# A change to a kernel

A Trainium2 kernel in Tile. Each change is traced through the code before it is run; then its result is given, and at the end why.

## The inputs

From the reference program:

~~~python
D_MODEL = 1024
BATCH = 1
SEQ = 1024
DEPTH = 2
DEC_BATCH = 1
DEC_SEQ = 32
PAST_LEN = 512
CHUNK = 64
Q_BLOCK = 128
MLA_HEADS = 4
MLA_NOPE = 64
MLA_ROPE = 32
MLA_V = 64
MLA_Q_LORA = 384
MLA_KV_LORA = 256
ROPE_THETA = 10000.0
GDN_HEADS = 4
GDN_DK = 128
GDN_DV = 128
CONV_W = 4
FOX_HEADS = 4
FOX_HD = 64
FOX_BIAS_INIT = 3.0
N_MEM = 256
MEM_HEADS = 4
MEM_HD = 128
D_FF = 4 * D_MODEL
ALPHA = (2 * DEPTH) ** 0.25
BETA = (8 * DEPTH) ** -0.25
LN_EPS = 1e-5
RMS_EPS = 1e-6
GDN_QK = GDN_HEADS * GDN_DK
GDN_V = GDN_HEADS * GDN_DV
GDN_CONV_DIM = 2 * GDN_QK + GDN_V
FOX_W = FOX_HEADS * FOX_HD
MLA_W = MLA_HEADS * MLA_V
MIX_WIDTH = MLA_W + GDN_V + FOX_W
MEM_W = MEM_HEADS * MEM_HD
IN_SPLITS = (MLA_Q_LORA, MLA_KV_LORA + MLA_ROPE, GDN_QK, GDN_QK, GDN_V, GDN_V, GDN_HEADS, GDN_HEADS,
             FOX_W, FOX_W, FOX_W, FOX_HEADS)
IN_DIM = sum(IN_SPLITS)
kernel_name = 'hybrid_streaming_encoder_step'
~~~

The reference program's inputs, by name, type and shape:

~~~text
x_prompt: float32 [1, 1024, 1024]
x_sample: float32 [1, 32, 1024]
cache_mla_ckv: float32 [2, 1, 512, 256]
cache_mla_kpe: float32 [2, 1, 512, 32]
cache_fox_k: float32 [2, 1, 512, 4, 64]
cache_fox_v: float32 [2, 1, 512, 4, 64]
cache_fox_logf: float32 [2, 1, 512, 4]
state_gdn: float32 [2, 1, 4, 128, 128]
state_gdn_conv: float32 [2, 1, 3, 1536]
cache_mem_k: float32 [2, 1, 256, 4, 128]
cache_mem_v: float32 [2, 1, 256, 4, 128]
mem_prompt: float32 [1, 256, 1024]
ln_in_g: float32 [1024]
ln_in_b: float32 [1024]
w_in: float32 [2, 1024, 3500]
qa_g: float32 [2, 384]
kva_g: float32 [2, 256]
w_uq: float32 [2, 384, 384]
w_ukv: float32 [2, 256, 512]
gdn_conv_w: float32 [2, 4, 1536]
gdn_a_log: float32 [2, 4]
gdn_dt_bias: float32 [2, 4]
gdn_norm_g: float32 [2, 128]
fox_bf: float32 [2, 4]
w_out: float32 [2, 1024, 1024]
w_xq: float32 [2, 1024, 512]
w_mk: float32 [2, 1024, 512]
w_mv: float32 [2, 1024, 512]
w_xo: float32 [2, 512, 1024]
w_ff1: float32 [2, 1024, 4096]
w_ff2: float32 [2, 4096, 1024]
ln_g: float32 [2, 3, 1024]
ln_b: float32 [2, 3, 1024]
~~~

## The kernel

This version passes the check below. Parts that the changes do not touch are left out, as marked.

~~~python
import math
from contextlib import ExitStack
import numpy as np
import concourse.bass as bass
import concourse.tile as tile
from concourse import mybir
F32 = mybir.dt.float32
F32R = mybir.dt.float32r
BF16 = mybir.dt.bfloat16
AF = mybir.ActivationFunctionType
ALU = mybir.AluOpType
AX = mybir.AxisListType
D = 1024
SEQ = 1024
NS = 32
T = SEQ + NS
# ... lines 17 to 21 left out
ROW = 1062
H = 4
NT = SEQ // 128
# ... lines 25 to 30 left out
    for _ in a:
        for _ in range(n):
            next(b, None)
    for _ in b:
        pass
class Net:
    def __init__(self, ctx, tc, I, O):
        self.tc, self.nc, self.I, self.O = tc, tc.nc, I, O
        self.sb = ctx.enter_context(tc.tile_pool(name="sb", bufs=1))
        self.pp = ctx.enter_context(tc.tile_pool(name="pp", bufs=1, space=bass.MemoryType.PSUM))
        self.dp = ctx.enter_context(tc.tile_pool(name="dp", bufs=1, space=bass.MemoryType.DRAM))
        self.n = 0
        self.last_pv = []
        self.nsc = 0
        self.todo = None
    BUFS = dict(u=6, r=6, k=1, x=4, q=3, gq=1, m=4, ln=2, S=3, sv=1, sqk=2, ws=2)
    PSUM = dict(w=3, s=2, t=1, o=2)
    def nm(self, s):
        self.n += 1
        return f"{s}_{self.n}"
    def tl(self, tag, shape, dt=F32, name="t", bufs=None):
        return self.sb.tile(list(shape), dt, tag=tag, bufs=bufs or self.BUFS[tag], name=self.nm(name))
    def col(self, name, n, bufs=1):
        return self.sb.tile([128, n], F32, tag="c_" + name, bufs=bufs, name=self.nm(name))
    def ps(self, tag):
        return self.pp.tile([128, 512], F32, tag=tag, bufs=self.PSUM[tag], name=self.nm("ps" + tag))
    def const(self, shape, dt, name):
        return self.sb.tile(shape, dt, tag=name, bufs=1, name=name)
    def dram(self, name, shape, dt=F32):
        return self.dp.tile(shape, dt, name=self.nm(name), tag=name, bufs=2)
    def split(self, hi, lo, src, eng=None):
# ... lines 62 to 64 left out
        mm = self.nc.tensor.matmul
        mm(ps, lhs[0], rhs[0], start=first, stop=False)
        mm(ps, lhs[0], rhs[1], start=False, stop=False)
        return mm(ps, lhs[1], rhs[0], start=False, stop=last)
    def unit(self, src, cols=1024, tags="ww"):
        lo, hi = (self.tl(t, [128, 1024], F32R, name="wu", bufs=8 if t == "w" else None) for t in tags)
# ... lines 71 to 77 left out
    def rsqrt(self, out, x, eps, scale=1.0):
        self.nc.scalar.activation(out, x, AF.Ln, bias=eps, scale=scale)
        self.nc.scalar.activation(out, out, AF.Exp, scale=-0.5)
# ... lines 81 to 90 left out
        self.ident = self.cst[:, C_ID:C_ID + 128]
# ... lines 92 to 108 left out
        self.ones = self.const([128, 128], F32, "ones")
# ... lines 110 to 114 left out
        self.eps6 = self.const([128, 1], F32, "eps6")
        nc.vector.memset(self.eps6, 1e-6)
    def layer_norm(self, Y, g, b, X, c, dst, pe=""):
        nc = self.nc
        c0 = c * CW
# ... lines 120 to 145 left out
        rs = self.tl("q", [128, CW], name="lnr")
# ... lines 147 to 160 left out
    def new_y(self, src, fill=True):
# ... lines 162 to 170 left out
    def proj(self, W, rhs, nk, evict, chunks=range(NCH), order=None):
# ... lines 172 to 182 left out
        nc.scalar.activation(t, y, AF.Exp, scale=-1.0)
        nc.scalar.activation(t, t, AF.Ln, bias=1.0)
        nc.scalar.activation(t, t, AF.Exp, scale=-1.0)
# ... lines 186 to 188 left out
        S = lambda name, n=36: self.col(name, n)
        pt = self.ps("t")
# ... lines 191 to 204 left out
        nc.scalar.activation(e, ab, AF.Exp, scale=-1.0)
# ... lines 206 to 214 left out
        beta = S("beta")
# ... lines 216 to 240 left out
        eG, eGL, dk = S("eG"), S("eGL"), S("dk")
# ... lines 242 to 245 left out
        pr = self.ps("t")
# ... lines 247 to 252 left out
    def gdn_proj(self, l, h, X, more=(), park=False):
# ... lines 254 to 302 left out
        W = self.k3(self.unit(I["w_in"][l, 4 * h + 3]), 8)
# ... lines 304 to 311 left out
        out = self.tl("u", [128, 4, ROW], name="qkvz")
        for j, n in enumerate((1059, 1059, 1059, T)):
            nc.gpsimd.dma_start(out[:, j, :n], far[j, :, :n])
# ... lines 315 to 343 stand in the diff
            m = 15 - j
            nc.vector.tensor_mul(pr[:, :, :m], L[:, j:j + 1, j + 1:].to_broadcast([128, 8, m]),
                                 W[:, :, j:j + 1].to_broadcast([128, 8, m]))
            nc.vector.tensor_add(W[:, :, j + 1:], W[:, :, j + 1:], pr[:, :, :m])
    def level(self, Z, T, TT, R, nb, nt):
# ... lines 349 to 351 left out
        ps = lambda: self.ps("s")[:p, :32 * nt].rearrange("p (t n) -> p t n", t=nt)
        pq = ps()
        for b, t in bs:
            nc.tensor.matmul(pq[b, t], Z[b, t], T[b, t], start=True, stop=True)
        nc.vector.tensor_add(R, pq, self.cst[:p, None, C_EY1:C_EY1 + 32].to_broadcast([p, nt, 32]))
        py = ps()
# ... lines 358 to 364 stand in the diff
        nc.scalar.dma_start(Gb, src[None].to_broadcast([128, NT, 128]))
        for t in range(NT):
            nc.vector.scalar_tensor_tensor(Gb[:, t], Gb[:, t], gt["G"][:, t, h:h + 1], self.Mg, ALU.subtract, ALU.min)
        nc.scalar.activation(Gb, Gb, AF.Exp)
        Nt = self.tl("r", [128, NT, 128], name="Nt")
        for t in range(0, NT, 2):
            pa = self.ps("s").rearrange("p (t a n) -> p t a n", t=2, a=2)
            for i in range(2):
# ... lines 373 to 382 stand in the diff
        v = lambda p, t=NT: p.rearrange("p (t n) -> p t n", t=t)
        W, pr, L = v(inv[:, 0:128], 8), v(inv[:, 128:256], 8), v(inv[:, 256:512], 16)
        R, TTw, T64 = v(inv[:, 0:256]), v(inv[:, 256:512]), v(inv[:, 512:1024])
        T, Z = T64[:, :, 0:32], T64[:, :, 32:64]
        TT = Nt
        dg = [(slice(32 * b, 32 * b + 32), slice(None), slice(32 * b, 32 * b + 32)) for b in range(4)]
# ... lines 389 to 406 left out
        py = self.level(Z, T, TTw, R, 4, NT)
# ... lines 408 to 411 left out
        for b in (1, 3, 0, 2):
            nc.vector.transpose(TT[dg[b]], py[32 * b:32 * b + 32])
        pq = v(self.ps("s"))
# ... lines 415 to 421 stand in the diff
            Q = T64[:, t, 0:32]
            nc.tensor.matmul(px[0:32, t, 0:32], Q[32:64], TT[32:64, t, 32:64], start=True, stop=True)
# ... lines 424 to 428 left out
        pq = v(self.ps("s"))
# ... lines 430 to 433 left out
        for t in range(NT):
            mm = nc.tensor.matmul(px[0:64, t], T64[64:128, t], TT[64:128, t, 64:128], start=True, stop=True)
# ... lines 436 to 449 left out
    def gdn_step(self, S, kT, qT, TT, Pt, kd, vs, eG, eGL, nb2, o, n, first=False):
        nc = self.nc
        m = lambda: self.tl("m", [128, 128], name="m")
        rr = m()
# ... lines 454 to 461 left out
        p2 = self.ps("o")
        nc.tensor.matmul(p2[:n, 0:128], TT, rr[:n], start=True, stop=True)
        vr = m()
# ... lines 465 to 467 left out
        p4 = self.ps("o")
# ... lines 469 to 477 left out
    def gdn_out(self, l, h, o, rq, z):
        nc = self.nc
        ss = self.col("oss", 8, 2)
        scr = self.tl("m", [128, 128], name="scr")
# ... lines 482 to 484 left out
        self.rsqrt(f, ss, self.eps6, scale=1.0 / 128)
# ... lines 486 to 488 left out
        for t in range(0, NT, 4):
# ... lines 490 to 492 left out
            for a in range(0, 512, 256):
                c0 = 128 * t + a
                b, raw = self.mix_tile("gq", 256)
                nc.vector.scalar_tensor_tensor(raw, pt[:, a:a + 256], self.par(l, P_GNG), z[:, c0:c0 + 256], ALU.mult, ALU.mult)
                self.to_mix(2 + h, slice(0, 128), c0, 256, b, raw)
    def mix_tile(self, tag, m):
        b = self.tl(tag, [128, 2, 256], F32R, name="mxs")
        return b, b[:, 1, :m].bitcast(F32)
    def to_mix(self, tl, rows, c0, m, b, raw):
        nc = self.nc
        p = slice(0, rows.stop - rows.start)
        self.split(b[p, 0, :m], b[p, 1, :m], raw[p])
        nc.gpsimd.dma_start(self.mix[tl, rows, :, c0:c0 + m], b[p, :, :m].bitcast(F32))
# ... lines 506 to 524 stand in the diff
            cs = slice(128 * t, 128 * t + 128)
            S = self.gdn_step(S, k[:, cs], q[:, cs], TT[:, t], Pt[:, t], kd[:, t], vs[:, t],
                              gt["eG"][:, t, h:h + 1], gt["eGL"][:, t, h:h + 1], nb2[:, t:t + 1], o[:, t], 128, first=t == 0)
        nc.gpsimd.dma_start(O["gdn"][l, 0, h], S)
        self.gdn_out(l, h, o, rq, z)
# ... lines 530 to 535 stand in the diff
        for h in range(H):
            nc.vector.scalar_tensor_tensor(Gb[:n, h], Gb[:n, h], gt["G"][:n, 8, h:h + 1], self.Mg[:n, :n], ALU.subtract, ALU.min)
        nc.scalar.activation(Gb[:n], Gb[:n], AF.Exp)
        pa = self.ps("t").rearrange("p (h a n) -> p h a n", h=H, a=4)
        for h in range(H):
            q, k = self.samp[:, h, 0], self.samp[:, h, 1]
# ... lines 542 to 548 stand in the diff
        at = lambda a: a[:n, None, :].to_broadcast([n, H, 32])
        nc.vector.tensor_mul(Z, Nt[:n], at(self.lev[:, 0]))
# ... lines 551 to 559 left out
    def gdn_sample_step(self, l, gt, TT, Gb):
# ... lines 561 to 563 left out
        S, vs = two("sS")
        kd, o = two("skd")
        rr, vr = two("srr")
        nc.sync.dma_start(S, I["state"][l].rearrange("h k v -> k h v"))
        hs = range(H)
# ... lines 569 to 575 stand in the diff
            for h in hs:
                nc.scalar.activation(dst[:n, h], pt[:n, h], AF.Copy, scale=sc(h))
        yield
        pk, pq = v4(self.ps("o")), v4(self.ps("o"))
# ... lines 580 to 583 left out
        for h in hs:
            nc.vector.scalar_tensor_tensor(rr[:n, h], pk[:n, h], c(gt["eG"], h), vs[:n, h], ALU.mult, ALU.subtract)
            nc.scalar.activation(o[:n, h], pq[:n, h], AF.Copy, scale=c(gt["eG"], h))
        yield
        p2 = v4(self.ps("o"))
# ... lines 589 to 595 stand in the diff
            nc.tensor.matmul(p3[:, h], kd[:n, h], vr[:n, h], start=True, stop=True)
        for h in hs:
            nc.tensor.matmul(p4[:n, h], Gb[:n, h], vr[:n, h], start=True, stop=True)
        for h in hs:
            nc.vector.scalar_tensor_tensor(S[:, h], S[:, h], gt["eGL"][:, 8, h:h + 1], p3[:, h], ALU.mult, ALU.add)
        nc.gpsimd.dma_start(O["gdn"][l, 1].rearrange("h k v -> k h v"), S)
# ... lines 602 to 610 stand in the diff
        pt = self.ps("t")
        for h in hs:
            nc.tensor.transpose(pt[:, n * h:n * h + n], o[:n, h], self.ident[:n, :n])
        b, raw = self.mix_tile("q", H * n)
        s3 = lambda a: a.rearrange("p (h n) -> p h n", h=H)
        nc.vector.scalar_tensor_tensor(s3(raw), s3(pt[:, :H * n]), self.par(l, P_GNG), z, ALU.mult, ALU.mult)
# ... lines 617 to 687 stand in the diff
        nc = self.nc
        n = NS
        s1, s2 = self.ps("w"), self.ps("w")
        for h in range(H):
            pr = slice(32 * h, 32 * h + 32)
            nc.tensor.matmul(s1[pr, :], q[:kk, h], K(h), start=True, stop=True, tile_position=(0, 32 * h))
            nc.tensor.matmul(s2[pr, 0:n], q[:kk, h], kn[:kk, h], start=True, stop=True, tile_position=(0, 32 * h))
        P = self.tl("r", [128, ROW], name="sP")
# ... lines 696 to 700 left out
        st = self.col("ssm", 8, 2)
# ... lines 702 to 710 left out
        PT = self.tl("r", [128, 5, 128], name="sPT")
# ... lines 712 to 734 left out
    def rms_chunk(self, raw, n, g):
# ... lines 736 to 744 left out
        rs = self.tl("q", [128, CW], name="rmr")
# ... lines 746 to 748 left out
    def raw_unit(self, src, cols=1024):
# ... lines 750 to 752 left out
    def mla_lora(self, l, X):
# ... lines 754 to 761 stand in the diff
        for i0, n, g, up in ((20, 3, P_QAG, self.up_q), (23, 2, P_KVG, self.up_kv)):
            if n == 3:
                U = [self.raw_unit(I["w_uq"][l, hp], 768) for hp in range(2)]
            else:
                U = self.raw_unit(I["w_ukv"][l])
            W = [self.k3(self.unit(I["w_in"][l, i0 + i]), 8) for i in range(n)]
            for c in range(NCH):
                raw = self.tl("x", [128, 3, CW], name="lora")
# ... lines 770 to 800 left out
    def up_kv(self, l, U, raw, c):
        nc, O = self.nc, self.O
        c0, n = c * CW, min(CW, SEQ - c * CW)
        nc.gpsimd.dma_start(O["ckv"][l].rearrange("(i p) t -> p i t", p=128)[:, :, c0:c0 + CW], raw[:, :2])
        wk, wv = (U[:, a:a + 512].rearrange("p (k m) -> p k m", k=2) for a in (0, 512))
        for hp in range(2):
# ... lines 807 to 817 left out
        for a, b in ((0, 128), (128, 256), (256, n), (n, CW)):
            m = b - a
            if not m:
                continue
# ... lines 822 to 833 stand in the diff
        self.mvp = self.dram("mvp", [PAST, 256])
        U = self.raw_unit(I["w_ukv"][l])
        wk, wv = (U[:, a:a + 512].rearrange("p (k m) -> p k m", k=2) for a in (0, 512))
        raw = self.tl("x", [128, 2, 512], name="ckp")
        nc.sync.dma_start(raw, I["ckv_past"][l])
        for hp in range(2):
# ... lines 840 to 854 left out
    def kpe(self, l, misc):
# ... lines 856 to 870 left out
        nc.scalar.dma_start(self.kped[:, 1], s2[64:96, :T].bitcast(F32))
# ... lines 872 to 890 stand in the diff
        return v
    def mla_head(self, h):
        A = self.tl("u", [128, 4, ROW], F32R, name="mlaA")
# ... lines 894 to 898 left out
    def mla_sample(self, l):
        nc, I = self.nc, self.I
        K = [self.tl("r", [128, 2, 512], name="mlaK") for _ in range(2)]
        for hp in range(2):
            nc.sync.dma_start(K[hp][0:64], self.mkp[hp].rearrange("(a p) n -> p a n", a=2))
            for hh in range(2):
# ... lines 905 to 914 stand in the diff
                self.mm3(ps, [a[0:96, i, q0:q0 + 128] for i in range(2)],
                         [a[0:96, 2 + i, lo:lo + w] for i in range(2)], True, not diag)
# ... lines 917 to 936 stand in the diff
                cs = slice(c * CW, (c + 1) * CW)
# ... lines 938 to 953 left out
        for t in range(NT + 1):
            n = 128 if t < NT else NS
            c0 = 128 * t
            ps = self.ps("w")
# ... lines 958 to 969 stand in the diff
        nc, I = self.nc, self.I
        f3 = gt["logf"]
# ... lines 972 to 989 left out
        pt = self.ps("t")
# ... lines 991 to 1018 left out
    def fox_sample(self, l):
        nc, I, f = self.nc, self.I, self.frd
        ld = nc.sync.dma_start
        K = [self.tl("r", [128, 2, 512], name="foxK") for _ in range(2)]
        qs, ks = (self.tl("sqk", [128, H, NS], name="fqs") for _ in range(2))
        nc.vector.memset(qs[64:66], 1.0)
        nc.vector.memset(ks[64:66], 1.0)
        for hp in range(2):
# ... lines 1027 to 1031 left out
        for x, a in enumerate((qs, ks)):
            for h in range(H):
                ld(a[0:64, h], self.fsd[2 * x + h // 2, 64 * (h % 2):64 * (h % 2) + 64])
# ... lines 1035 to 1045 stand in the diff
                qc = slice(q0, q0 + 128)
                nc.tensor.matmul(ps, a[:, 0, qc], a[:, 2, lo:lo + w], start=True, stop=False)
                nc.tensor.matmul(ps, a[0:68, 1, qc], a[0:68, 3, lo:lo + w], start=False, stop=not diag)
# ... lines 1049 to 1055 stand in the diff
            def evict(c, ps):
                y = Y[m // 4][:, m % 4, c * CW:(c + 1) * CW]
# ... lines 1058 to 1062 left out
    def pair_units(self, src):
        U = []
# ... lines 1065 to 1068 left out
    def mem_kv(self, l):
        nc, I, O = self.nc, self.I, self.O
        self.kvd[l] = self.dp.tile([128, H, 1024], F32, name=f"kvd_{l}", tag=f"kvd_{l}", bufs=1)
        M = []
# ... lines 1073 to 1112 left out
        scale = 128.0 ** -0.5
        P = self.tl("q", [128, 2, 256], name="mP")
        st = self.col("msm", 4, 4)
        mx, sm = st[:, 0:2], st[:, 2:4]
        ps = self.ps("w").rearrange("p (b n) -> p b n", b=2)
        for b in range(2):
            self.mm3(ps[:, b], [x[:, c + 128 * b:c + 128 * b + 128] for x in q], (KV[:, 0], KV[:, 1]), True, True)
        nc.vector.tensor_reduce(mx, ps, axis=AX.X, op=ALU.max)
# ... lines 1121 to 1129 left out
        pt = self.ps("s")
# ... lines 1131 to 1133 left out
        pr = self.tl("x", [128, 2, 512], F32R, name="mPT")
        nc.scalar.copy(pr[:, 0], pt)
        nc.vector.tensor_sub(pr[:, 1], pt, pr[:, 0].bitcast(F32))
        po = self.ps("o")
# ... lines 1138 to 1145 left out
        scale = 128.0 ** -0.5
        KV = self.tl("u", [128, H, 2, 256], name="KVs")
        nc.sync.dma_start(KV, I["mem_past"][l])
        ps = self.ps("w")
        for h in range(H):
            nc.tensor.matmul(ps[n * h:n * h + n, :256], qs[:, h], KV[:, h, 0], start=True, stop=True, tile_position=(0, n * h))
        P = self.tl("q", [128, 256], name="msP")
        st = self.col("ssm", 8, 2)
# ... lines 1154 to 1159 left out
        pt = self.ps("s")
        for t in range(2):
            nc.tensor.transpose(pt[:, 128 * t:128 * t + 128], P[:, 128 * t:128 * t + 128], self.ident)
        PT = self.tl("q", [128, 256], name="msPT")
        nc.scalar.copy(PT, pt[:, :256])
        yield
        po = self.ps("o")
# ... lines 1167 to 1174 left out
    def ffn(self, l, X, Y, norm):
# ... lines 1176 to 1178 left out
        for g in range(8):
# ... lines 1180 to 1203 left out
            else:
                U = self.pair_units(I["w_ff2"][l, g])
# ... lines 1206 to 1208 left out
    def layer(self, l, X, xd, last):
        nc, I, O = self.nc, self.I, self.O
# ... lines 1211 to 1217 stand in the diff
        gt = self.gates(l, misc)
        self.kpe(l, misc)
# ... lines 1220 to 1223 left out
        for h in (2, 3):
            y = self.gdn_proj(l, h, X, park=True)
            self.gdn_head(l, h, gt, y)
# ... lines 1227 to 1266 stand in the diff
        order = (2, 3, 4, 5, 0, 1, 6, 7)
        load = lambda k, cs: [nc.sync.dma_start(M[x][k // 4][:, k % 4, cs].bitcast(F32), self.mix[k, :, x, cs]) for x in range(2)]
# ... lines 1269 to 1277 left out
        X = M
# ... lines 1279 to 1282 left out
        U = [self.k3(self.unit(I["w_xq"][l, h]), 8) for h in range(H)]
        q = [[self.tl("rrrkrrrx"[4 * x + h], [128, ROW], F32R, name="xq") for x in range(2)] for h in range(H)]
        qs = self.tl("sqk", [128, H, NS], name="xqs")
# ... lines 1286 to 1301 left out
        rest = self.mem_sample(l, qs, [x[:, :, SEQ:T] for x in M])
# ... lines 1303 to 1311 left out
        X = [[M[x], self.tl("u", [128, 4, ROW], F32R, name="X")] for x in range(2)]
# ... lines 1313 to 1366 left out
    A = {k: np.asarray(v) for k, v in x.items()}
# ... lines 1368 to 1408 left out
    col = lambda a: a.reshape(-1, 128).T
# ... lines 1410 to 1437 left out
    for name, shape in _OUTS.items():
# ... lines 1439 to 1457 left out
~~~

## The check

Each version is built for the chip and then run in the instruction-level simulator with its race detector on. The run must end, and the outputs must be finite and agree with the reference within bounds. A version can fail by a data race, a semaphore race, a deadlock, NaN or inf, wrong values, a read of memory that it has not written, or a refusal by the build. The simulator fills memory that was never written with NaN and refuses most reads of bytes that still belong to an earlier tile. Tile gives a tile its slot at its first write; tiles of one tag take their slots in the order in which the code first writes them, while other ready work may be reordered; a deadlock over slots is found when the kernel is built.

## Change 1, to the kernel above

~~~diff
--- before.py
+++ after.py
@@ -315,29 +315,32 @@
         for j in range(4):
             nc.gpsimd.dma_start(self.samp[:, h, j], far[j, :, 1027:1059] if j < 3 else far[j, :, SEQ:T])
         return out
-    def gdn_scalars(self, gt, h, q, k):
-        nc = self.nc
-        S = lambda name, n=9: self.col("d" + name, n, bufs=2)
-        pss = self.ps("s")
-        ss = S("ss", 18)
-        for j, y in enumerate((q, k)):
-            sq = self.tl("r", [128, ROW], name="sq")
-            nc.scalar.activation(sq[:, :1059], y[:, :1059], AF.Square)
-            for t in range(NT + 1):
-                c, n = (128 * t, 128) if t < NT else (1027, NS)
-                nc.tensor.matmul(pss[:n, 9 * j + t:9 * j + t + 1], sq[:, c:c + n], self.ones[:, 0:1], start=True, stop=True)
-            nc.vector.memset(ss[:, 9 * j + 8:9 * j + 9], 1.0)
-            nc.vector.tensor_copy(ss[:, 9 * j:9 * j + 8], pss[:, 9 * j:9 * j + 8])
-            nc.vector.tensor_copy(ss[:NS, 9 * j + 8:9 * j + 9], pss[:NS, 9 * j + 8:9 * j + 9])
-        r = S("r", 18)
-        self.rsqrt(r, ss, self.eps6)
-        rk = r[:, 9:18]
-        irk, nb2, rq = S("irk"), S("nb2"), S("rq")
-        nc.vector.scalar_tensor_tensor(irk, ss[:, 9:18], 1e-6, rk, ALU.add, ALU.mult)
+    def gdn_norms(self, ssk, beta):
+        nc = self.nc
+        n = ssk.shape[-1]
+        rk, irk, nb2 = (self.col(a, 8, bufs=2)[:, :n] for a in ("drk", "dirk", "dnb2"))
+        self.rsqrt(rk, ssk, self.eps6)
+        nc.vector.scalar_tensor_tensor(irk, ssk, 1e-6, rk, ALU.add, ALU.mult)
         nc.vector.tensor_mul(nb2, rk, rk)
-        nc.vector.scalar_tensor_tensor(nb2, nb2, -1.0, gt["beta"][:, :, h], ALU.mult, ALU.mult)
-        nc.vector.tensor_scalar_mul(rq, r[:, 0:9], 128.0 ** -0.5)
-        return irk, nb2, rq
+        nc.vector.scalar_tensor_tensor(nb2, nb2, -1.0, beta, ALU.mult, ALU.mult)
+        return irk, nb2
+    def gdn_rq(self, q):
+        nc = self.nc
+        sq = self.tl("r", [128, ROW], name="sq")
+        nc.scalar.activation(sq[:, :SEQ], q[:, :SEQ], AF.Square)
+        ps = self.ps("s")
+        for t in range(NT):
+            g, a = t % 4, t // 4
+            nc.tensor.matmul(ps[32 * g:32 * g + 32, 128 * a:128 * a + 128], self.ones[:, 0:32], sq[:, 128 * t:128 * t + 128],
+                             start=True, stop=True, tile_position=(0, 32 * g))
+        for a in range(2):
+            m = self.tl("m", [128, 128], name="ssq")
+            nc.scalar.copy(m, ps[:, 128 * a:128 * a + 128])
+            nc.tensor.transpose(ps[:, 256 + 128 * a:384 + 128 * a], m, self.ident)
+        rq = self.col("drq", 8, bufs=2)
+        self.rsqrt(rq, ps[:, 256:512].rearrange("p (t n) -> p t n", n=32)[:, :, 0], self.eps6)
+        nc.vector.tensor_scalar_mul(rq, rq, 128.0 ** -0.5)
+        return rq
     def substitute(self, L, W, pr):
         nc = self.nc
         for j in range(15):
@@ -358,7 +361,7 @@
         for b, t in bs:
             nc.tensor.matmul(py[b, t], TT[b, t], R[b, t], start=True, stop=True)
         return py
-    def gdn_tri(self, h, gt, q, k, nb2):
+    def gdn_tri(self, h, gt, q, k):
         nc = self.nc
         Gb = self.tl("r", [128, NT, 128], name="Gb")
         src = gt["gd"][0:32].rearrange("(t h) n -> h t n", h=H)[h]
@@ -373,10 +376,15 @@
                 cs = slice(128 * (t + i), 128 * (t + i) + 128)
                 nc.tensor.matmul(pa[:, i, 0], k[:, cs], k[:, cs], start=True, stop=True)
                 nc.tensor.matmul(pa[:, i, 1], k[:, cs], q[:, cs], start=True, stop=True)
-            for i in range(2):
-                nc.vector.scalar_tensor_tensor(Nt[:, t + i], pa[:, i, 0], nb2[:, t + i:t + i + 1], Gb[:, t + i], ALU.mult, ALU.mult)
+            nc.vector.tensor_mul(Nt[:, t:t + 2], pa[:, :, 0], Gb[:, t:t + 2])
             nc.vector.tensor_mul(Gb[:, t:t + 2], pa[:, :, 1], Gb[:, t:t + 2])
-        return Nt, Gb
+        scr = self.tl("r", [128, NT, 128], name="dg")
+        nc.vector.tensor_mul(scr, Nt, self.ident[:, None, :].to_broadcast([128, NT, 128]))
+        ssk = self.col("dssk", 8, bufs=2)
+        nc.vector.reduce_sum(ssk, scr, axis=AX.X)
+        irk, nb2 = self.gdn_norms(ssk, gt["beta"][:, :NT, h])
+        nc.vector.tensor_mul(Nt, Nt, nb2[:, :, None].to_broadcast([128, NT, 128]))
+        return Nt, Gb, irk, nb2
     def gdn_inverse(self, Nt):
         nc = self.nc
         inv = self.tl("r", [128, 1024], name="inv")
@@ -415,7 +423,7 @@
         for t in range(NT):
             nc.tensor.matmul(pq[32:64, t, 0:32], Nt[0:32, t, 32:64], T64[0:32, t, 0:32], start=True, stop=True)
             nc.tensor.matmul(pq[96:128, t, 0:32], Nt[64:96, t, 96:128], T64[64:96, t, 0:32], start=True, stop=True)
-        self.inv_act = nc.scalar.copy(T64[32:64, :, 0:32], pq[32:64, :, 0:32]).ins
+        nc.scalar.copy(T64[32:64, :, 0:32], pq[32:64, :, 0:32])
         nc.vector.tensor_copy(T64[96:128, :, 0:32], pq[96:128, :, 0:32])
         px = v(self.ps("s"))
         for t in range(NT):
@@ -506,19 +514,16 @@
     def gdn_head(self, l, h, gt, y):
         nc, O = self.nc, self.O
         q, k, v, z = (y[:, j] for j in range(4))
-        with self.tc.issue_after(self.inv_act) if h >= 2 else ExitStack():
-            irk, nb2, rq = self.gdn_scalars(gt, h, q, k)
         if h < 2:
             for j, (a, c) in enumerate(((q, 1027), (k, 1027), (v, 1027), (z, SEQ))):
                 nc.scalar.copy(self.samp[:, h, j], a[:, c:c + NS])
-        for j, a in enumerate((irk, nb2, rq)):
-            nc.scalar.copy(self.ssc[:, j, h:h + 1], a[:, 8:9])
-        Nt, Pt = self.gdn_tri(h, gt, q, k, nb2)
+        Nt, Pt, irk, nb2 = self.gdn_tri(h, gt, q, k)
         TT = self.gdn_inverse(Nt)
         cols = [128 * t for t in range(NT)]
         with self.tc.issue_after(self.last_inv):
             kd = self.token_major(self.tl("k", [128, NT, 128], name="kd"), k, cols, 128, gt["dk"][:, :, h])
             vs = self.token_major(v[:, :SEQ].rearrange("p (t n) -> p t n", t=NT), v, cols, 128, irk)
+            rq = self.gdn_rq(q)
         o = vs
         S = None
         for t in range(NT):
@@ -530,6 +535,19 @@
     def gdn_sample(self, l, gt):
         nc, I, O = self.nc, self.I, self.O
         n = NS
+        sq = self.tl("r", [128, H, 2, NS], name="ssq")
+        nc.scalar.activation(sq, self.samp[:, :, 0:2], AF.Square)
+        pss = self.ps("s")
+        for j in range(2):
+            for h in range(H):
+                nc.tensor.matmul(pss[:n, 4 * j + h:4 * j + h + 1], sq[:, h, j], self.ones[:, 0:1], start=True, stop=True)
+        ss = self.col("sssq", 8)
+        nc.vector.memset(ss, 1.0)
+        nc.vector.tensor_copy(ss[:n], pss[:n, 0:8])
+        self.irk, self.nb2 = self.gdn_norms(ss[:, 4:8], gt["beta"][:, 8])
+        self.rq = self.col("srq", 4)
+        self.rsqrt(self.rq, ss[:, 0:4], self.eps6)
+        nc.vector.tensor_scalar_mul(self.rq, self.rq, 128.0 ** -0.5)
         w = self.tl("gq", [128, 4, H, 32], name="sw")
         Gb, Nt, TT, W = (w[:, j] for j in range(4))
         nc.scalar.dma_start(Gb[:n], gt["gd"][None, 32:36, 0:n].to_broadcast([n, H, n]))
@@ -542,7 +560,7 @@
             nc.tensor.matmul(pa[:n, h, 0], k, k, start=True, stop=True)
             nc.tensor.matmul(pa[:n, h, 1], k, q, start=True, stop=True)
         for h in range(H):
-            nc.vector.scalar_tensor_tensor(Nt[:n, h], pa[:n, h, 0], self.ssc[:n, 1, h:h + 1], Gb[:n, h], ALU.mult, ALU.mult)
+            nc.vector.scalar_tensor_tensor(Nt[:n, h], pa[:n, h, 0], self.nb2[:n, h:h + 1], Gb[:n, h], ALU.mult, ALU.mult)
         nc.vector.tensor_mul(Gb[:n], pa[:n, :, 1], Gb[:n])
         x = self.tl("r", [128, 3, H, 32], name="sR")
         Z, R, T, TTw = x[:n, 0], x[:n, 1], x[:n, 2], W[:n]
@@ -569,7 +587,7 @@
         v4 = lambda p: p.rearrange("p (h d) -> p h d", h=H)
         q, k, v, z = (self.samp[:, :, j] for j in range(4))
         c = lambda a, h: a[:n, 8, h:h + 1]
-        for src, dst, sc in ((k, kd, lambda h: c(gt["dk"], h)), (v, vs, lambda h: self.ssc[:n, 0, h:h + 1])):
+        for src, dst, sc in ((k, kd, lambda h: c(gt["dk"], h)), (v, vs, lambda h: self.irk[:n, h:h + 1])):
             pt = v4(self.ps("t"))
             for h in hs:
                 nc.tensor.transpose(pt[:n, h], src[:, h], self.ident)
@@ -589,7 +607,7 @@
         for h in hs:
             nc.tensor.matmul(p2[:n, h], TT[:n, h], rr[:n, h], start=True, stop=True)
         for h in hs:
-            nc.vector.tensor_scalar_mul(vr[:n, h], p2[:n, h], self.ssc[:n, 1, h:h + 1])
+            nc.vector.tensor_scalar_mul(vr[:n, h], p2[:n, h], self.nb2[:n, h:h + 1])
         yield
         p3, p4 = v4(self.ps("o")), v4(self.ps("o"))
         for h in hs:
@@ -602,9 +620,9 @@
         nc.vector.tensor_add(o[:n], p4[:n], o[:n])
         ss, f = self.col("sss", 4), self.col("sof", 4)
         for h in hs:
-            nc.scalar.activation(rr[:n, h], o[:n, h], AF.Square, scale=self.ssc[:n, 2, h:h + 1], accum_out=ss[:n, h:h + 1])
+            nc.scalar.activation(rr[:n, h], o[:n, h], AF.Square, scale=self.rq[:n, h:h + 1], accum_out=ss[:n, h:h + 1])
         self.rsqrt(f[:n], ss[:n], self.eps6[:n], scale=1.0 / 128)
-        nc.vector.tensor_mul(f[:n], f[:n], self.ssc[:n, 2])
+        nc.vector.tensor_mul(f[:n], f[:n], self.rq[:n])
         for h in hs:
             nc.vector.tensor_scalar_mul(o[:n, h], o[:n, h], f[:n, h:h + 1])
         yield
@@ -617,71 +635,64 @@
         self.split(b[:, 0, :H * n], b[:, 1, :H * n], raw)
         for h in hs:
             nc.scalar.dma_start(self.mix[2 + h, :, :, SEQ:T], b[:, :, n * h:n * h + n].bitcast(F32))
-    def attend(self, blocks, V, scale, tl, hrow, c0):
-        nc, tc = self.nc, self.tc
-        Ps, nks, rs = [], [], []
-        for pieces in blocks:
-            P = self.tl("r", [128, ROW], name="P")
-            st = self.col("sm", 8, 6)
-            mx, sm = st[:, 0:3], st[:, 4:8]
-            pss = []
+    def attend(self, heads, V, scale, tl, c0):
+        nc = self.nc
+        st = self.col("sm", 16, 3)
+        mx, sm, nm = (st[:, a:a + 4].rearrange("p (i h) -> p i h", i=2) for a in (0, 4, 8))
+        nm = nm[:, 0]
+        n = len(heads[0])
+        pss = {}
+        for h, pieces in enumerate(heads):
             for i, (nk, w, fn) in enumerate(pieces):
                 self.nsc += 1
-                ps = self.ps("wwwt"[self.nsc % 4])
+                ps = pss[h, i] = self.ps("wwwt"[self.nsc % 4])
                 fn(ps[:, :w])
-                nc.vector.reduce_max(mx[:, i:i + 1], ps[:, :nk], axis=AX.X)
-                pss.append(ps)
-            n = len(pieces)
-            nc.vector.tensor_scalar(mx[:, 2:3], mx[:, 0:1], mx[:, n - 1:n], -scale, ALU.max, ALU.mult)
+                nc.vector.reduce_max(mx[:, i, h:h + 1], ps[:, :nk], axis=AX.X)
+        if n > 1:
+            nc.vector.tensor_max(mx[:, 0], mx[:, 0], mx[:, 1])
+        nc.vector.tensor_scalar_mul(nm, mx[:, 0], -scale)
+        Ps = []
+        for h, pieces in enumerate(heads):
+            P = self.tl("r", [128, ROW], name="P")
             k0 = 0
             for i, (nk, w, fn) in enumerate(pieces):
-                nc.scalar.activation(P[:, k0:k0 + nk], pss[i][:, :nk], AF.Exp, bias=mx[:, 2:3], scale=scale,
-                                     accum_out=sm[:, i:i + 1])
+                nc.scalar.activation(P[:, k0:k0 + nk], pss[h, i][:, :nk], AF.Exp, bias=nm[:, h:h + 1], scale=scale,
+                                     accum_out=sm[:, i, h:h + 1])
                 k0 += nk
-            if n > 1:
-                nc.vector.tensor_add(sm[:, 0:1], sm[:, 0:1], sm[:, 1:2])
-            nc.vector.reciprocal(sm[:, 2:3], sm[:, 0:1])
             Ps.append(P)
-            nks.append(k0 // 128)
-            rs.append(sm[:, 2:3])
-        self.later(lambda: self.attend_out(Ps, nks, rs, V, tl, hrow, c0))
+        if n > 1:
+            nc.vector.tensor_add(sm[:, 0], sm[:, 0], sm[:, 1])
+        r = self.tl("m", [128, 128], name="ri")
+        nc.vector.reciprocal(r.rearrange("p (h d) -> p h d", h=2), sm[:, 0, :, None].to_broadcast([128, 2, 64]))
+        self.later(lambda: self.attend_out(Ps, k0 // 128, r, V, tl, c0))
     def later(self, fn):
         todo, self.todo = self.todo, fn
         if todo:
             todo()
-    def attend_out(self, Ps, nks, rs, V, tl, hrow, c0):
+    def attend_out(self, Ps, kts, r, V, tl, c0):
         nc, tc = self.nc, self.tc
         po = self.ps("o")
-        kts = nks[1]
         with tc.issue_after(self.last_pv[-2]) if len(self.last_pv) > 1 else ExitStack():
             for k0 in range(0, kts, 2):
+                ks = range(k0, min(k0 + 2, kts))
                 pt = self.ps("s")
-                pr = self.tl("x", [128, 2, 512], F32R, name="PT")
-                spans = ((0, 512),) if k0 + 1 < nks[0] else ((0, 256), (384, 512))
-                for i in range(2):
-                    for b in range(2):
-                        if k0 + i < nks[b]:
-                            c = 256 * i + 128 * b
-                            nc.tensor.transpose(pt[:, c:c + 128], Ps[b][:, 128 * (k0 + i):128 * (k0 + i) + 128], self.ident)
-                        else:
-                            nc.gpsimd.memset(pr[:, :, 256:384].bitcast(F32), 0.0)
-                for a, e in spans:
-                    nc.scalar.copy(pr[:, 0, a:e], pt[:, a:e])
-                    nc.vector.tensor_sub(pr[:, 1, a:e], pt[:, a:e], pr[:, 0, a:e].bitcast(F32))
-                for i in range(2):
-                    k = k0 + i
-                    for x in range(2):
-                        nc.tensor.matmul(po[:, :256], V[:, k], pr[:, x, 256 * i:256 * i + 256], start=k == 0 and x == 0,
-                                         stop=k == kts - 1 and x == 1)
-            for b in range(2):
-                mm = nc.tensor.matmul(po[0:64, 256 + 128 * b:384 + 128 * b], rs[b].to_broadcast([128, 64]), self.ident,
-                                      start=True, stop=True)
+                PT = self.tl("x", [128, 2, 2, 128], name="PT")
+                for k in ks:
+                    for h in range(2):
+                        c = 256 * (k - k0) + 128 * h
+                        nc.tensor.transpose(pt[:, c:c + 128], Ps[h][:, 128 * k:128 * k + 128], self.ident)
+                m = len(ks)
+                nc.scalar.copy(PT[:, :m].rearrange("p i h n -> p (i h n)"), pt[:, :256 * m])
+                for k in ks:
+                    for h in range(2):
+                        nc.tensor.matmul(po[64 * h:64 * h + 64, 0:128], V[:, k, 64 * h:64 * h + 64], PT[:, k - k0, h],
+                                         start=k == 0, stop=k == kts - 1)
+            mm = nc.tensor.transpose(po[:, 128:256], r, self.ident)
         self.last_pv.append(mm.ins)
-        b, raw = self.mix_tile("q", 256)
-        nc.scalar.copy(raw[0:64], po[64:128, :256])
-        nc.vector.tensor_add(raw[0:64], po[0:64, :256], raw[0:64])
-        nc.vector.tensor_mul(raw[0:64], po[0:64, 256:512], raw[0:64])
-        self.to_mix(tl, slice(hrow, hrow + 64), c0, 256, b, raw)
+        b, raw = self.mix_tile("q", 128)
+        nc.scalar.copy(raw, po[:, 0:128])
+        nc.vector.tensor_mul(raw, po[:, 128:256], raw)
+        self.to_mix(tl, slice(0, 128), c0, 128, b, raw)
     def mask(self, ps, m):
         self.nc.tensor.matmul(ps, self.idb, m, start=False, stop=True)
     def attend_sample(self, kk, q, kn, K, Vn, Vp, mask, scale, tl0):
@@ -754,8 +765,7 @@
         I, L0 = self.I, l * P_LAYER
         self.mqd = self.dram("mqd", [H, 96, 2, T])
         self.mkd = self.dram("mkd", [2, 128, 2, SEQ])
-        self.mvd = self.dram("mvd", [SEQ, 512])
-        self.mvn = self.dram("mvn", [NS, 256])
+        self.mvd = self.dram("mvd", [T, 256])
         self.mqs = self.tl("sqk", [128, H, NS], name="qs")
         self.mks = self.tl("sqk", [128, H, NS], name="ks")
         todo = ()
@@ -822,12 +832,7 @@
             ps = self.ps("w")
             for k in range(2):
                 nc.tensor.matmul(ps[:m, :256], raw[:, k, a:b], wv[:, k], start=k == 0, stop=k == 1)
-            if a < n:
-                self.park_v(self.mvd[c0 + a:c0 + b], ps, m)
-            else:
-                f = self.tl("q", [128, 256], name="vn")
-                nc.scalar.copy(f[:m], ps[:m, :256])
-                nc.gpsimd.dma_start(self.mvn, f[:m])
+            self.park_v(self.mvd[c0 + a:c0 + b], ps, m)
     def mla_past(self, l):
         nc, I = self.nc, self.I
         self.mkp = self.dram("mkp", [2, 128, PAST])
@@ -872,19 +877,13 @@
         self.kpen = self.tl("kpen", [128, NS], name="kpen", bufs=1)
         nc.vector.tensor_copy(self.kpen[64:96], t[64:96, SEQ:T])
     def park_v(self, dst, ps, n=128):
-        nc = self.nc
-        b = self.tl("q", [128, H, 128], F32R, name="vb")[:n]
-        p4 = ps[:n, :256].rearrange("p (h d) -> p h d", h=H)
-        nc.scalar.copy(b[:, :, 0:64], p4)
-        nc.vector.tensor_sub(b[:, :, 64:128], p4, b[:, :, 0:64].bitcast(F32))
-        nc.gpsimd.dma_start(dst, b.rearrange("p h d -> p (h d)").bitcast(F32))
-    def load_v(self, src, name):
-        V = self.tl("u", [128, H, ROW], F32R, name=name)
-        src = src.rearrange("(t p) d -> p t d", p=128)
-        for h in range(H):
-            self.nc.sync.dma_start(V[:, h, :SEQ].rearrange("p (t d) -> p t d", t=NT).bitcast(F32),
-                                   src[:, :, 128 * h:128 * h + 128])
-        return [V[:, h, :SEQ].rearrange("p (t d) -> p t d", t=NT) for h in range(H)]
+        f = self.tl("q", [128, 256], name="vb")
+        self.nc.scalar.copy(f[:n], ps[:n, :256])
+        self.nc.gpsimd.dma_start(dst, f[:n])
+        return f
+    def load_v(self, V, src):
+        self.nc.sync.dma_start(V, src[0:SEQ].rearrange("(t p) d -> p t d", p=128))
+        return V
     def sample_v(self, src, name):
         v = self.tl("sv", [128, H, 64], name=name)
         self.nc.sync.dma_start(v[:NS].rearrange("p h d -> p (h d)"), src)
@@ -905,10 +904,10 @@
                 nc.sync.dma_start(K[hp][64:96, hh], I["kpe_past"][l])
         Vp = self.tl("r", [128, 4, H, 64], name="mlaVp")
         nc.sync.dma_start(Vp.rearrange("p t h d -> p t (h d)"), self.mvp.rearrange("(t p) d -> p t d", p=128))
-        return self.attend_sample(96, self.mqs, self.mks, lambda h: K[h // 2][0:96, h % 2], self.sample_v(self.mvn, "mlaVn"), lambda i, h: Vp[:, i, h],
+        return self.attend_sample(96, self.mqs, self.mks, lambda h: K[h // 2][0:96, h % 2], self.sample_v(self.mvd[SEQ:T], "mlaVn"), lambda i, h: Vp[:, i, h],
                            None, 96.0 ** -0.5, 0)
-    def mla_attend(self, h, a, V, g):
-        def scores(q0, lo, hi):
+    def mla_attend(self, hp, A, V, b):
+        def scores(a, q0, lo, hi):
             w = max(hi - lo, 256)
             def fn(ps):
                 diag = hi == q0 + 128
@@ -917,20 +916,17 @@
                 if diag:
                     self.mask(ps[:, hi - lo - 128:hi - lo], self.mmla)
             return hi - lo, w, fn
-        self.attend_pair(scores, V[h], 96.0 ** -0.5, h // 2, 64 * (h % 2), g)
-    def attend_pair(self, scores, V, scale, tl, hrow, g):
-        blocks = []
-        for b in (2 * g, 2 * g + 1):
-            ke = 128 * b + 128
-            cut = (0, ke) if ke <= 512 else (0, ke // 2, ke)
-            blocks.append([scores(128 * b, lo, hi) for lo, hi in zip(cut, cut[1:])])
-        self.attend(blocks, V, scale, tl, hrow, 256 * g)
+        self.attend_pair(scores, A, V, 96.0 ** -0.5, hp, hp, b)
+    def attend_pair(self, scores, A, V, scale, hp, tl, b):
+        ke = 128 * b + 128
+        cut = (0, ke) if ke <= 512 else (0, ke // 2, ke)
+        heads = [[scores(a, 128 * b, lo, hi) for lo, hi in zip(cut, cut[1:])] for a in A[2 * hp:2 * hp + 2]]
+        self.attend(heads, V[:, :, 128 * hp:128 * hp + 128], scale, tl, 128 * b)
     def fox_proj(self, l, X):
         nc, I, O = self.nc, self.I, self.O
         self.foxd = self.dram("foxd", [4, 128, 2, T])
         self.fsd = self.dram("fsd", [4, 128, NS])
-        self.fvd = self.dram("fvd", [SEQ, 512])
-        self.fvn = self.dram("fvn", [NS, 256])
+        self.fvd = self.dram("fvd", [T, 256])
         for i in range(4):
             W = self.k3(self.unit(I["w_in"][l, 16 + i]), 8)
             def evict(c, ps):
@@ -958,12 +954,7 @@
             for k in range(8):
                 w = [a[:, 256 * (k % 4):256 * (k % 4) + 256] for a in us[k // 4]]
                 self.mm3(ps[:n, :256], [x[k // 4][:, k % 4, c0:c0 + n] for x in X], w, k == 0, k == 7)
-            v = self.tl("q", [128, 256], name="fv")
-            nc.scalar.copy(v[:n], ps[:n, :256])
-            if t < NT:
-                self.park_v(self.fvd[c0:c0 + 128], ps)
-            else:
-                nc.gpsimd.dma_start(self.fvn, v[:n])
+            v = self.park_v(self.fvd[c0:c0 + n], ps, n)
             nc.gpsimd.dma_start(O["fv"][l, c0:c0 + n], v[:n])
             yield
     def fox_cum(self, l, gt):
@@ -1035,11 +1026,11 @@
             ld(a[65 - x:66 - x], f[None, 0:4, x, 128:160])
         Vp = self.tl("r", [128, 4, H, 64], name="foxVp")
         ld(Vp.rearrange("p t h d -> p t (h d)"), I["fv_past"][l].rearrange("(t p) d -> p t d", p=128))
-        return self.attend_sample(66, qs, ks, lambda h: K[h // 2][0:66, h % 2], self.sample_v(self.fvn, "foxVn"), lambda i, h: Vp[:, i, h],
+        return self.attend_sample(66, qs, ks, lambda h: K[h // 2][0:66, h % 2], self.sample_v(self.fvd[SEQ:T], "foxVn"), lambda i, h: Vp[:, i, h],
                            self.cst[:, C_FXS:C_FXS + NS], 64.0 ** -0.5, 6)
-    def fox_attend(self, h, a, V, g):
-        nc = self.nc
-        def scores(q0, lo, hi):
+    def fox_attend(self, hp, A, V, b):
+        nc = self.nc
+        def scores(a, q0, lo, hi):
             w = max(hi - lo, 256)
             def fn(ps):
                 diag = hi == q0 + 128
@@ -1049,7 +1040,7 @@
                 if diag:
                     self.mask(ps[:, hi - lo - 128:hi - lo], self.mfox)
             return hi - lo, w, fn
-        self.attend_pair(scores, V[h], 64.0 ** -0.5, 6 + h // 2, 64 * (h % 2), g)
+        self.attend_pair(scores, A, V, 64.0 ** -0.5, hp, 6 + hp, b)
     def add_proj(self, Y, units, nk, rhs, ms, chunks=range(NCH), first=True, order=None):
         nc = self.nc
         for m in ms:
@@ -1211,7 +1202,6 @@
         L0 = l * P_LAYER
         self.mix = self.dram("mix", [8, 128, 2, T])
         self.samp = self.tl("samp", [128, H, 4, NS], name="samp", bufs=1)
-        self.ssc = self.tl("ssc", [128, 3, H], name="ssc", bufs=1)
         W = self.k3(self.unit(I["w_misc"][l]), 8)
         misc = self.tl("x", [128, ROW], name="misc")
         y = self.gdn_proj(l, 0, X, [(W, lambda c, ps: nc.scalar.copy(misc[:, c * CW:(c + 1) * CW], ps))])
@@ -1227,40 +1217,37 @@
         self.mla_lora(l, X)
         weave(self.fox_proj(l, X), self.mla_past(l), 1)
         TT, Gb = self.gdn_sample(l, gt)
-        V = self.load_v(self.mvd, "mlaV")
+        V = self.tl("u", [128, 2, NT, 256], name="V")
+        Vm = self.load_v(V[:, 0], self.mvd)
         A = [self.mla_head(h) for h in range(H)]
         step = self.gdn_sample_step(l, gt, TT, Gb)
-        for h in range(H):
+        for hp in range(2):
             rest = ()
-            for g in range(NT // 2):
-                self.mla_attend(h, A[h], V, g)
-                if h == 1 and g == 2:
+            for b in range(NT):
+                self.mla_attend(hp, A, Vm, b)
+                if hp == 1 and b == 1:
                     rest = self.mla_sample(l)
                 elif rest:
                     rest[0]()
                     rest = rest[1:]
-                if h >= 2:
+                if hp and b > 1:
                     next(step, None)
-            while rest:
-                rest[0]()
-                rest = rest[1:]
-        V = self.load_v(self.fvd, "foxV")
+        for _ in step:
+            pass
+        Vf = self.load_v(V[:, 1], self.fvd)
         A = [self.fox_head(h) for h in range(H)]
         more = self.mem_kv(l) if l else iter(())
-        for h in range(H):
-            rest = ()
-            for g in range(NT // 2):
-                self.fox_attend(h, A[h], V, g)
-                if h < 2:
+        rest = ()
+        for hp in range(2):
+            for b in range(NT):
+                self.fox_attend(hp, A, Vf, b)
+                if not hp:
                     next(more, None)
-                if h == 1 and g == 1:
+                if hp == 0 and b == 6:
                     rest = self.fox_sample(l)
                 elif rest:
                     rest[0]()
                     rest = rest[1:]
-            while rest:
-                rest[0]()
-                rest = rest[1:]
         self.later(None)
         U = {m: self.k3(self.unit(I["w_out"][l, m]), 8) for m in range(4)}
         M = self.new_x()
~~~

### Trace

1. Inventory, in diff order.
- `gdn_scalars` is replaced by `gdn_norms` (columns drk, dirk, dnb2) and `gdn_rq` (one "r" tile, one "s" bank, two "m" tiles, column drq).
- `gdn_tri` takes the k norms from the diagonal of `Nt` and adds an "r" tile `dg` and column dssk.
- `inv_act` and its `issue_after` go. `gdn_head` is reordered.
- `gdn_sample` computes its own norms; `self.irk`, `self.nb2` and `self.rq` replace `ssc`.
- `attend` handles two heads over one query block: `st` of 16 columns, up to four score banks, `r` under "m". `attend_out` uses plain F32 PT and V.
- `mvd` and `fvd` become [T, 256]; `mvn` and `fvn` go. `V` is one "u" tile for both attentions.
- The layer loops change when the sample pieces and the GDN step run.

2. `gdn_rq` layout: does each token's sum land in its own column? For t=5, g=1 and a=1, `ones[:, 0:32]` is the stationary operand, so rows 32..63 of columns 128..255 all hold the sums of tokens 640..767. The copy `m` and its transpose put them in columns 256+128+32..+63, one token per partition. In the view `(t n)` with n=32 that is index 4+1=5. The eight column-tile matmuls write disjoint quadrants or columns, and each is a closed group. A later `start=True` clears bits, not data, as the Trainium skill's "PSUM" page states. The copy for a=1 and the transpose for a=0 share a bank, and Tile orders two engines on one bank. The layout is right.

3. `gdn_tri` diagonal: is `Nt` there equal to k·k? `Gb` is exp(min(G[n]-G[p], Mg)). The same `Gb` multiplies k·q for `Pt`, which needs weight 1 on the diagonal. Mg's definition is left out, but a masked diagonal would have lost that term in `Pt` already. `ssk` is therefore [128, 8], and `gt["beta"][:, :NT, h]` matches. The later broadcast of nb2 is per partition and per t, as the old scalar was. "r" is first written as Gb, Nt, dg, inv, sq: five, with dg dead before inv is needed. This closes on those shapes.

4. Sample norms: who writes `samp` before the Square? For h<2 it is the copies in `gdn_head`; for h≥2 it is the DMAs in `gdn_proj`. All precede `gdn_sample` and cover j=0 and 1. Column 4*j+h puts q in 0..3 and k in 4..7, and `ss[:, 4:8]` goes to `gdn_norms` with `beta[:, 8]`, which is [128, 4]. Rows 32..127 hold 1.0 from the memset. The dirk and dnb2 slots are not asked for again until the next layer, after `for _ in step: pass`. Every read of the old `ssc` in the printed lines is changed.

5. Score banks: can four live banks be had? `"wwwt"[self.nsc % 4]` over any four consecutive counts gives three w and one t, against w=3 and t=1. For b=0..3 there is one piece per head, two banks. For b=4, ke=640 and the cut is 0, 320, 640: four banks, exactly enough. Nothing else asks for w or t between the first score and the last Exp. The scores then wait for the P slots.

6. P slots: P(b) under "r" can need the release of P(b-1), read by an `attend_out` written later in the code. That work needs s, x, o and q, none of which attend(b) holds, so it can be taken first. The `issue_after` points to an older entry of `last_pv`. No cycle from this pair alone.

7. Softmax operands: `mx[:, 0]` is [128, 2], and index 1 is used only when n>1. `nm[:, h:h + 1]` is the Exp bias. `sm[:, 0, :, None]` broadcasts to [128, 2, 64], matching `r` viewed as (h d). The lambda captures `k0` of its own call, final at 128(b+1), so kts=b+1. `r` lives across one deferral: about two of four "m" slots.

8. `attend_out`: for b=0, ks=(0), m=1, and PT[:, :1] is 256 columns, all written by two transposes. For b=7, k0=6 gives k=6 and 7, with stop at 7. Do the interleaved groups clear each other? Head 0 writes partitions 0..63 and head 1 writes 64..127 of one bank. The zero region is bank × quadrants written, so quadrants 0,1 and 2,3 are independent. The transpose of `r` follows the last group and leaves columns 0..127 in place. po[64h+d, q] times 1/sum at the same row is correct. V's columns 128*hp+64*h are head 2hp+h. M=64 at partition 64 is a legal column tile; other matmuls in the file also omit `tile_position` with a nonzero output start. Both operands are F32, and each VectorE operation has one PSUM input.

9. Mix destinations: MLA goes to tile hp with rows 0..127; old h//2 with 64*(h%2) gives the same. Fox goes to 6+hp. The b blocks cover columns 0..1023, each once.

10. V sources: `up_kv` in the third chunk has n=320, so its last span (320, 352) writes rows 1024..1055 of `mvd`. Fox t=8 has c0=1024, n=32. `mvd[SEQ:T]` is [32, 256], as `sample_v` wants. `load_v` fills V[:, 0] and V[:, 1] separately, each before use. "u" holds V and four heads, five of six. Fox head 0 takes the sixth, and the others follow the release of MLA heads.

11. Interleave: the MLA sample now starts at hp=1, b=1, and the GDN step starts at b=2, so they overlap, where the old code flushed the sample first. The step's three `two(...)` tiles come from a tag in left-out lines. Were that tag "r", with K, K and Vp still held, six slots might be too few and a cycle possible. Nothing printed settles it. PSUM tags are used and released inside a segment, since pk and pq are consumed before the yield.

12. Leftover pieces: MLA has six turns after b=1 and fox has nine. The number that `attend_sample` returns is left out; more than six would drop sample output. The four-head body suggests fewer. The step is drained explicitly, and `more` still gets eight calls.

13. Weighing: layouts, bank lifetimes and accumulation groups close on printed lines. The residual risks are a slot deadlock from the new overlap and unflushed pieces, both resting on unseen lines. The riskiest new access is the pair of interleaved groups in `po`, closed by `po[64 * h:64 * h + 64, 0:128]` lying in separate quadrants. The forecast is a pass, with deadlock the next most likely.

Verdict before the run: it passes the check (chance of passing: 73 in 100).

### Result

The version passed the check.

## Why change 1 passed

A near version produced NaN or inf:

~~~text
NonfiniteError: mix_99_634 has 4096 nan elements, 9.090909090909092%
~~~

From that version to this one (the hunks that bear on the fault; 14 others are left out):

~~~diff
--- before.py
+++ after.py
@@ -1222,6 +1238,6 @@
         A = [self.fox_head(h) for h in range(H)]
         more = self.mem_kv(l) if l else iter(())
+        rest = ()
         for hp in range(2):
-            rest = ()
             for b in range(NT):
                 self.fox_attend(hp, A, Vf, b)
~~~

The easiest place to break is the hand-over of the fox sample work between the two head pairs. `rest = self.fox_sample(l)` runs at `if hp == 0 and b == 6`, so only b=7 is left in that pass for `rest[0]()`. The remaining pieces must survive into hp=1, and they do because `rest = ()` stands before `for hp in range(2):`. That gives 1 + 8 = 9 turns.

The near version had `rest = ()` inside that loop. After one piece, hp=1 began by discarding the others, and no flush loop followed. The message fits: 4096 of 45056 elements (9.09%) is 128 partitions by 32 columns in a [128, 352] region. These are likely sample columns SEQ to T of `self.mix` for a fox tile, never written and therefore NaN when `load` fetched them. The message names the `mix` buffer, but not which of its eight tiles or the missing writer.

The kernel before the change also reset `rest` per head, but its `while rest:` loop emptied the list within the same head. In the MLA loop the reset inside is harmless, since the sample starts at hp=1, b=1, has six turns left, and no further pass follows.

The deciding rule comes from the code (every piece must be called) and from the check's NaN filling. The simulator pass shows nothing more about the chip.

The trace in hindsight. Step 12 decided it by counting turns, "MLA has six turns after b=1 and fox has nine". Both counts are right. The nine holds only because `rest = ()` sits outside the head-pair loop; the trace did not quote that line, and step 13 named the groups in `po` as riskiest instead. 

Steps 11 and 12 left two doubts on left-out lines: the tag behind `two(...)` and the number of pieces from `attend_sample`. The pass settles both for this build: no slot cycle arises, and six and nine turns suffice for a correct output. Step 3 inferred from `Pt` that Mg keeps the diagonal; its definition is left out, and the pass agrees with the inference.

To carry over. When deferred pieces are started in one loop pass and finished in the next, and a flush loop is removed, check where the list is reset and count the calls left after the start on each pass.
